# A change to a kernel

A Trainium2 kernel in raw Bass. Each change is traced through the code before it is run; then its result is given, and at the end why.

## The inputs

From the reference program:

~~~python
D_MODEL = 2048
BATCH = 1
SEQ = 256
DEPTH = 1
SSM_WIDTH = D_MODEL // 2
SSM_GROUP = 16
SSM_GROUPS = SSM_WIDTH // SSM_GROUP
SSM_STATE = 64
DT_MIN = 0.001
DT_MAX = 0.1
ATTN_HEADS = 8
HEAD_DIM = 128
ATTN_WIDTH = ATTN_HEADS * HEAD_DIM
MOBA_BLOCK = 256
MOBA_TOPK = 3
Q_BLOCK = 128
REL_BUCKETS = 32
REL_MAX_DIST = 128
D_FF = 4 * D_MODEL
N_MOD = 6
EPS = 1e-6
NEG_INF = -1e30
IN_WIDTH = SSM_WIDTH + 3 * ATTN_WIDTH + 2 * D_MODEL
NSA_WIDTH = D_MODEL // 2
NSA_HEADS = NSA_WIDTH // HEAD_DIM
NSA_KV_HEADS = max(1, NSA_HEADS // 4)
NSA_GROUP = NSA_HEADS // NSA_KV_HEADS
CMP_LEN = 32
CMP_STRIDE = 16
SLC_LEN = 64
N_SELECT = 16
FORCED_SCORE = 1e4
WINDOW = 512
WIN_BLOCK = 128
SLC_Q_CHUNK = 32
RNN_WIDTH = D_MODEL - NSA_WIDTH
RNN_BLOCKS = RNN_WIDTH // HEAD_DIM
RNN_BLOCK_DIM = RNN_WIDTH // RNN_BLOCKS
CONV_WIDTH = 4
LRU_C = 8.0
PEER_HEADS = 8
PEER_KEYS = 128
PEER_EXPERTS = PEER_KEYS * PEER_KEYS
PEER_TOPK = 16
PEER_DQ = 256
PEER_TOK_CHUNK = 128
ROPE_THETA = 10000.0
def setup_inputs(seed=0):
    out = dict(first_inputs(seed))
    for name, value in second_inputs(seed + 1).items():
        if name != "x":
            out[name + "_2"] = value
    return out
def setup_inputs(seed=0):
    import zlib
    import numpy as np
    out = dict(_drawn_inputs(seed))
    spreads = {}
    factors = {'rel_bias': 3.039,
     'norm_mix_g': 8.0,
     'ssm_a_re': 64.0,
     'ssm_a_im': 64.0,
     'ssm_log_dt': 64.0,
     'ssm_b_re': 64.0,
     'ssm_b_im': 64.0,
     'ssm_c_re': 64.0,
     'ssm_c_im': 64.0,
     'b_glu': 8.0,
     'norm_mlp_g': 5.101,
     'norm_mix_g_2': 6.627,
     'norm_ffn_g_2': 28.847,
     'q_norm_g_2': 8.0,
     'k_norm_g_2': 8.0,
     'cmp_pe_k_2': 185.983,
     'cmp_pe_v_2': 90.723,
     'gate_b_2': 6.156,
     'conv_b_2': 5.11,
     'lru_ba_2': 8.0,
     'lru_bi_2': 5.716,
     'out_g_attn_2': 58.659,
     'out_g_rnn_2': 67.644}
    for name, (base, spread) in spreads.items():
        noise = np.random.default_rng([zlib.crc32(name.encode()), seed]).standard_normal(out[name].shape)
        drawn = base * np.exp(spread * noise) if base else spread * noise
        out[name] = jnp.asarray(drawn.astype(out[name].dtype))
    for name, factor in factors.items():
        out[name] = (out[name] * factor).astype(out[name].dtype)
    return out
~~~

## The kernel

This version passes the check below. Parts that the changes do not touch are left out, as marked.

~~~python
from contextlib import ExitStack
import numpy as np
import concourse.bass as bass
from concourse import mybir
F32 = mybir.dt.float32
F32R = mybir.dt.float32r
I32 = mybir.dt.int32
U32 = mybir.dt.uint32
ALU = mybir.AluOpType
ACT = mybir.ActivationFunctionType
AX = mybir.AxisListType
P = 128
T = 256
D = 2048
# ... lines 15 to 19 left out
    at = 0
# ... lines 21 to 33 left out
RAW, HI, AHEAD = 6, 4, 3
PAN = {}
def _panels():
    at = 0
# ... lines 38 to 42 left out
        PAN[name] = at
        at += n
    return at
PANELS = _panels()
ORDER = list(range(PANELS))
HEAD = []
def _heads():
    at = PAN["qkv"]
    for h in range(8):
        HEAD.append(at)
        for i in range(3):
            for half in range(2):
                ORDER[at] = PAN["qkv"] + 16 * i + 2 * h + half
                at += 1
        if h == 0:
            first = at
            for n in range(8):
                ORDER[at] = PAN["qkv"] + 48 + n
                at += 1
# ... lines 62 to 72 stand in the diff
    ORDER[wq + 10:] = [keys, *range(wq + 10, wq + 32), keys, keys + 1]
    PAN["first_keys"], PAN["wq_rest"], PAN["keys"] = wq + 10, wq + 11, wq + 33
_choice()
STREAM = len(ORDER)
for _start in (PAN["u"], PAN["out"], PAN["ff"], PAN["xr"], PAN["out2"], PAN["wq"]):
    ORDER[_start:_start + 8] = [_start + i for i in (0, 2, 4, 6, 1, 3, 5, 7)]
# ... lines 79 to 86 left out
        self.engine, self.semaphore, self.n = engine, semaphore, 0
    def __call__(self, instruction, wait=True):
# ... lines 89 to 94 left out
GRP = {}
FREED = []
def _groups():
    at, count = 0, {"a": 0, "d": 0, "f": 0}
    for name, n, by in (
        ("u", 8, "a"), ("head0", 3, "a"), ("glu", 8, "a"), ("heads", 21, "a"), ("merge", 16, "d"), ("out", 16, "d"),
        ("ff1_0", 16, "f"), ("ff2_0", 16, "d"), ("ff1_1", 16, "f"), ("ff2_1", 16, "d"),
        ("ff1_2", 16, "f"), ("ff2_2", 16, "d"), ("ff1_3", 16, "f"), ("ff2_3", 16, "d"),
        ("in2", 37, "a"), ("out2", 16, "d"), ("wq", 16, "d"),
    ):
        GRP[name] = at
# ... lines 106 to 110 left out
def head_group(h):
    return GRP["head0"] if h == 0 else GRP["heads"] + 3 * (h - 1)
ADA_GROUPS, HALVES = 6, 4
# ... lines 114 to 117 left out
SC = float(P) ** -0.5
TWO_PI = (6.28125, 0.0019350051879882812, 3.0199159819e-07)
# ... lines 120 to 130 stand in the diff
    b -= 2
    return (min(64, 3 * max(b, 0) // 2), min(64, 3 * max(b + 1, 0) // 2))
# ... lines 133 to 138 left out
PLACES = [q % 12 if q < 48 else (0, 1, 2, 3, 10, 11)[q % 6] for q in range(64)]
# ... lines 140 to 143 left out
def _steps():
    dve, pe, of_half, out = 0, 0, {}, []
    for q in range(64):
# ... lines 147 to 149 left out
        else:
            dve += 1
            half = first_group(q)[0]
# ... lines 153 to 155 left out
STEPS = _steps()
BY_DVE = 64 - len(ON_PE)
def place_free(q):
    before = [r for r in range(q) if PLACES[r] == PLACES[q]]
# ... lines 160 to 176 left out
RELEASED = _released()
SLOT = [n % 2 if n < FIRST else (n - FIRST + 2) % SLOTS for n in range(4 * PICKS)]
USES = [SLOT[:n + 1].count(SLOT[n]) for n in range(4 * PICKS)]
# ... lines 180 to 186 stand in the diff
    for name, n in CON_N:
        CON[name] = (at, n)
        at += n
    return at
CONSTS = _consts()
SEMS = """
# ... lines 193 to 199 stand in the diff
"""
def constants():
    out = np.zeros((P, CONSTS), np.float32)
    def put(name, value):
        at, n = CON[name]
# ... lines 205 to 219 stand in the diff
    add, mul = np.zeros((P, 2, 16), np.float32), np.zeros((P, 2, 16), np.float32)
    for qc in range(2):
        for n in range(16):
            ok = (n < 15) & (16 * n + 31 <= qc * P + p)
            add[:, qc, n] = np.where(ok, 0.0, NEG)
            mul[:, qc, n] = ok
    put("cmp_add", add.reshape(P, 32))
    put("cmp_mul", mul.reshape(P, 32))
# ... lines 228 to 238 left out
    put("fold", np.tile(np.eye(32, dtype=np.float32), (4, 1)))
    return out
def build(nc, a):
    ctx = ExitStack()
    with ctx:
# ... lines 244 to 254 left out
        mix = sb("mix", [P, 2, T])
# ... lines 256 to 260 left out
        kcr = sb("kcr", [P, 2, 32])
# ... lines 262 to 266 left out
        with ExitStack() as over:
            raws_r = over.enter_context(nc.sbuf_tensor("raws_r", [P, RAW, 8, P], F32R))
        w_lo = [raws_r[:, i, :, :] for i in range(RAW)]
# ... lines 270 to 277 left out
        w_hi = [sb(f"w_hi{i}", [P, 8, P], F32R) for i in range(HI)]
        opa_both = sb("opa_both", [P, DC, 2, T], F32R)
        opa_hi, opa_lo = opa_both[:, :, 0, :], opa_both[:, :, 1, :]
        acts = sb("acts", [P, 32, T])
# ... lines 282 to 295 left out
        def flat(ap):
            return ap.rearrange("p a t -> p (a t)")
# ... lines 298 to 327 left out
        blk_both = [opb_flat[:, 2048 * i:2048 * i + 1920].rearrange("p (l x m) -> p l x m", l=32, x=2) for i in range(2)]
        turn_of = [acc16[:, 2 * i:2 * i + 2, :] for i in range(2)]
        v_tok2 = wide_b[:, 2, 0:1024].rearrange("p (k v d) -> p k v d", k=2, v=4)
        pct = wide_b[:, 3, :].rearrange("p (u q) -> p u q", u=16)
        turned = [acc16[0:60, 15, i * P:(i + 1) * P] for i in range(2)]
# ... lines 333 to 350 left out
        ps = ctx.enter_context(nc.psum_tensor("ps", [P, 8, 512], F32))
        S = {n: ctx.enter_context(nc.semaphore("s_" + n)) for n in SEMS.split()}
# ... lines 353 to 358 left out
        def cst(name):
            at, n = CON[name]
            return con[:, at:at + n]
        ident = cst("ident")
# ... lines 363 to 367 left out
        mean2, rs2 = [mix[:, :, :], sg[:, 0:2, :]], [rstd[:, :, :], sg[:, 2:4, :]]
        def modcol(v, n=DC, j=0):
            return mod[:, v * DC + j:v * DC + j + n]
        def wait_freed(engine, group):
            name, count = FREED[group]
            engine.wait_ge(S[name], count)
        block = ctx.enter_context(nc.Block())
        @block.sync
        def _(sp):
# ... lines 377 to 382 left out
            def load_a(q):
                if place_free(q):
                    name, count = place_free(q)
                    sp.wait_ge(S[name], count)
                half, k = first_group(q)
                sp.dma_start(place[PLACES[q]], a["ada"][HALVES * k + half]).then_inc(aland[PLACES[q]], 16)
            def load_first(p):
                name, count = STEPS[[q for q in range(64) if PLACES[q] == HALVES + p][-1]][:2]
# ... lines 391 to 435 left out
        def _(pe):
            def mm(out, lhs, rhs, start, stop):
                return nc.tensor.matmul(out, lhs, rhs, start=start, stop=stop)
            def panel(p, out, rhs, c0, first, last, ready=None):
                hi, lo = w_hi[p % HI], w_lo[p % RAW]
                pe.wait_ge(S["lo"], p + 1)
                for b in range(8):
                    if ready and c0 + b in ready[2]:
                        pe.wait_ge(S[ready[0]], ready[1] + ready[2][c0 + b] + 1)
                    mm(out, hi[:, b, :], rhs[0][:, c0 + b, :], first and b == 0, False)
                    mm(out, hi[:, b, :], rhs[1][:, c0 + b, :], False, False)
                    m = mm(out, lo[:, b, :], rhs[0][:, c0 + b, :], False, last and b == 7)
                m.then_inc(S["panel"], 1)
            def wide_panel(p, bank, both, c0, first, last, ready=None):
                hi, lo = w_hi[p % HI], w_lo[p % RAW]
# ... lines 451 to 462 left out
            opa, opb = (opa_hi, opa_lo), (opb_hi, opb_lo)
            def linear(p0, g0, rhs, groups=16, ready=None, beat=None, swapped=False, sums=None, between=None,
                       both=None):
                def half(j, x):
# ... lines 467 to 549 left out
            def direct_steps(q0, q1):
                for q in ON_PE:
                    if q0 <= q < q1:
                        half, k = first_group(q)
# ... lines 554 to 586 left out
            for g in range(8):
                wait_freed(pe, GRP["u"] + g)
# ... lines 589 to 709 left out
            wait_freed(pe, GRP["merge"] - 1)
# ... lines 711 to 718 left out
            for n in range(1, 16):
                wait_freed(pe, GRP["merge"] + n - 2)
# ... lines 721 to 728 left out
            wait_freed(pe, GRP["out"] - 2)
            linear(PAN["out"], GRP["out"], opa, ready=("op", 16, by(4)), beat=0, swapped=True, sums=plain_sums(4, 1),
                   both=opa_both)
            for q in range(4):
                linear(PAN["ff"] + 64 * q, GRP[f"ff1_{q}"], opa, ready=("op", 20, STARTS), beat=16 + 32 * q, swapped=q == 0,
                       both=opa_both)
                linear(PAN["ff"] + 64 * q + 32, GRP[f"ff2_{q}"], opb, ready=("hid", 16 * q, by(1)),
                       beat=32 + 32 * q, sums=double_sums(20, 2) if q == 3 else None, both=opb_both)
# ... lines 737 to 749 stand in the diff
                for b in range(8):
                    out = ps[:, 4 + b // 2, (b % 2) * T:(b % 2 + 1) * T]
                    mm(out, w_hi[p % 4][:, b, :], opb_hi[:, 8 + b, :], True, False)
                    mm(out, w_hi[p % 4][:, b, :], opb_lo[:, 8 + b, :], False, False)
                    m = mm(out, w_lo[p % RAW][:, b, :], opb_hi[:, 8 + b, :], False, True)
                m.then_inc(S["panel"], 1)
# ... lines 756 to 775 stand in the diff
            recurrent(0)
# ... lines 777 to 809 stand in the diff
            mm(ps[:, 2, 0:30], turned[0], ident[0:60, 0:30], True, False)
            mm(ps[:, 2, 0:30], turned[0], ident[0:60, 30:60], False, True).then_inc(S["kss"], 1)
            group(22)
            pe.wait_ge(S["vcc"], 1)
            for g in range(2):
                out = ps[0:15, 3, g * P:(g + 1) * P]
                mm(out, ident[0:60, 15 * g:15 * g + 15], turned[1], True, False)
                m = mm(out, ident[0:60, 30 + 15 * g:45 + 15 * g], turned[1], False, True)
            m.then_inc(S["vctp"], 1)
# ... lines 819 to 835 stand in the diff
            pe.wait_ge(S["zrot"], 5)
            for u in range(16):
                h, qc = u // 2, u % 2
                g = h // 4
                m = mm(ps[:, 3, 16 * u:16 * u + 15], acts[:, h, qc * P:(qc + 1) * P], kcn[:, 15 * g:15 * g + 15],
# ... lines 841 to 847 stand in the diff
            pe.wait_ge(S["zmean"], 5)
            wait_freed(pe, GRP["in2"] + 28)
            for v in range(4):
                for kc in range(2):
                    at = ((v % 2) * 2 + kc) * P
                    m = nc.tensor.transpose(ps[:, 2 + 2 * (v // 2), at:at + P], acts[:, 16 + v, kc * P:(kc + 1) * P],
                                            ident)
# ... lines 855 to 858 left out
            pe.wait_ge(S["zmean"], 6)
            pe.wait_ge(S["zrot"], 7)
# ... lines 861 to 905 left out
            linear(PAN["out2"], GRP["out2"], opb, ready=("yop", 0, by(2)), swapped=True, sums=plain_sums(52, 3),
                   both=opb_both)
            linear(PAN["wq"], GRP["wq"], opa, groups=4, ready=("op", 20 + 2 * PIECES, STARTS), swapped=True)
            def query(j):
                wait_freed(pe, GRP["wq"] + j - 4)
# ... lines 911 to 920 left out
            def key_scores(p, hps, c, b0):
                for hp in hps:
                    b = hp % 8
                    out = ps[:, b0 + hp // 4, (hp % 4) * P:(hp % 4 + 1) * P]
                    hi, lo = opb_hi[:, hp, c * P:(c + 1) * P], opb_lo[:, hp, c * P:(c + 1) * P]
# ... lines 926 to 932 left out
            pe.wait_ge(S["lo"], PAN["first_keys"] + 1)
            wait_freed(pe, GRP["wq"] + 3)
# ... lines 935 to 937 left out
            m.then_inc(S["panel"], 1)
            for j in range(5, 16):
                query(j)
            wait_freed(pe, GRP["wq"] + 15)
            pe.wait_ge(S["scc"], 2)
            pe.wait_ge(S["hfc"], 8)
            for x, hps in enumerate((range(4, 8), range(8, 16))):
                p = PAN["keys"] + x
                pe.wait_ge(S["lo"], p + 1)
                for c in range(2):
                    m = key_scores(p, hps, c, 4 * c)
                m.then_inc(S["panel"], 1)
# ... lines 950 to 968 left out
        def _(act):
            link = Chain(act, S["chain_a"])
            split_n = [0]
            def split_to(limit):
                for p in range(split_n[0], min(limit, STREAM)):
                    act.wait_ge(land[p % RAW], 16 * (BEFORE + p // RAW + 1))
                    if p >= HI:
                        act.wait_ge(S["panel"], p - HI + 1)
                    nc.scalar.activation(w_hi[p % HI][:, :, :].rearrange("p b n -> p (b n)"), raw[p % RAW],
                                         ACT.Copy).then_inc(S["hi"], 1)
                    split_n[0] = p + 1
            def take(p0, n, dst, swapped=False, between=None):
                for j in range(n):
                    done = halves(p0, j, swapped)[1] + 1
                    split_to(done + AHEAD)
                    act.wait_ge(S["panel"], done)
# ... lines 985 to 995 left out
            def square_row(group):
                def put(k):
                    wait_freed(act, group + k)
                    nc.scalar.activation(tmp[:, k, :], x_res[:, k, :], ACT.Square).then_inc(S["sq"], 1)
                return put
            def square_twice(group):
                def put(k):
                    wait_freed(act, group + k)
                    nc.scalar.activation(tmp[:, k, :], x_res[:, k, :], ACT.Square).then_inc(S["sq"], 1)
                    nc.scalar.activation(acts[:, k, :], x_res[:, k, :], ACT.Square,
                                         scale=col("norm_final_g", k)).then_inc(S["sq"], 1)
                return put
# ... lines 1008 to 1013 stand in the diff
                    s = slice(4 * j, 4 * j + 4)
                    nc.scalar.activation(tmp[:, s, :], x_res[:, s, :], ACT.Square).then_inc(S["sq"], 1)
                act.wait_ge(S["mean"], 1)
                inverse_root(rstd[:, 1, :], rstd[:, 0, :]).then_inc(S["rs"], 1)
# ... lines 1018 to 1023 left out
            def first_operand(shift):
                act.wait_ge(S["init"], 5)
                act.wait_ge(S["gn"], 1)
# ... lines 1027 to 1029 left out
            def operand(n, shift):
                act.wait_ge(S["gn"], n + 1)
# ... lines 1032 to 1038 left out
            def ready_root():
                link(nc.scalar.activation(stat[:, 4, 0:1], eps_t[:, 0:1], ACT.Abs_reciprocal_sqrt), wait=False)
# ... lines 1041 to 1062 left out
            act.wait_ge(S["ang"], 1)
# ... lines 1064 to 1081 left out
            nc.scalar.activation(mix[:, 0, :], ps[:, 1, 0:T], ACT.Copy).then_inc(S["k0c"], 1)
# ... lines 1083 to 1087 left out
            def take_head(h, i):
                p = HEAD[h] + 2 * i
                split_to(p + 2 + AHEAD)
                act.wait_ge(S["panel"], p + 2)
# ... lines 1092 to 1112 left out
            for n in range(8):
                split_to(PAN["glu"] + n + 1 + AHEAD)
                act.wait_ge(S["panel"], PAN["glu"] + n + 1)
# ... lines 1116 to 1135 left out
            def merged_high(j):
                wait_freed(act, GRP["merge"] + 4 * j + 3)
                s = slice(4 * j, 4 * j + 4)
                nc.scalar.activation(opa_hi[:, s, :], tmp[:, s, :], ACT.Copy).then_inc(S["nh"], 1)
            for n in range(16):
                base = PAN["merge"] + 6 * n
                for g in range(2):
                    split_to(base + 2 * g + 2 + AHEAD)
                    act.wait_ge(S["panel"], base + 2 * g + 2)
                    if g == 0:
                        wait_freed(act, GRP["merge"] + n - 2)
# ... lines 1147 to 1156 left out
            def hidden(q):
                for j in range(16):
                    done, n = halves(PAN["ff"] + 64 * q, j, q == 0)[1] + 1, 16 * q + j
                    split_to(done + AHEAD)
                    act.wait_ge(S["panel"], done)
                    if n >= 2:
                        act.wait_ge(S["hid"], n - 1)
                    nc.scalar.activation(mix[:, n % 2, :], ps[:, j % 4, T:2 * T], ACT.Copy).then_inc(S["fhalf"], 1)
# ... lines 1165 to 1167 left out
            def square_hidden(n):
# ... lines 1169 to 1171 left out
                nc.scalar.activation(opb_hi[:, n % 16, :], mix[:, n % 2, :], ACT.Copy).then_inc(S["ffc"], 1)
            for q in range(4):
                hidden(q)
                keep_up(PAN["ff"] + 64 * q + 32, 16, False, square_twice(GRP["ff2_3"]) if q == 3 else None)
            act.wait_ge(S["mean"], 2)
            nc.scalar.activation(sg[:, 1, :], sg[:, 0, :], ACT.Abs_reciprocal_sqrt, bias=eps_t[:, 1:2],
                                 scale=1.0 / D).then_inc(S["rs"], 1)
            row_root(3)
            operand(2, modcol(6))
# ... lines 1181 to 1194 stand in the diff
            def square(i):
                wait_freed(act, GRP["in2"] + (13, 15, 17, 19, 22, 24)[i])
                if i >= 2:
                    act.wait_ge(S["zss"], i - 1)
                A(square_of(i), acts[:, PAIRS[i]:PAIRS[i] + 2, :], ACT.Square).then_inc(S["zsq"], 1)
            def pair_root(k):
# ... lines 1201 to 1213 stand in the diff
            act.wait_ge(S["lsig"], 8)
            for k in range(8):
                link(A(r_buf[:, k, :], r_buf[:, k, :], ACT.Tanh, scale=sp4[:, k:k + 1]), wait=False)
            link.wait()
            A(q_buf, r_buf, ACT.Sqrt).then_inc(S["lsq"], 1)
# ... lines 1219 to 1228 left out
            pair_root(2)
            square(3)
# ... lines 1231 to 1246 stand in the diff
            pair_root(4)
            square(5)
# ... lines 1249 to 1269 left out
                A(acts[:, SQUARES[h], :], acts[:, h, :], ACT.Square).then_inc(S["ysq"], 1)
            for i in range(12):
# ... lines 1272 to 1278 stand in the diff
                        square_head((n - 10) // 4)
                if i == 10:
                    wait_freed(act, GRP["in2"] + 32)
                    A(acts[:, 28:32, :], acts[:, 28:32, :], ACT.Gelu).then_inc(S["lgel"], 1)
            wait_freed(act, GRP["in2"] + 36)
            A(acc16[:, 0:4, :], acc16[:, 0:4, :], ACT.Gelu).then_inc(S["lgel"], 1)
# ... lines 1285 to 1297 left out
            act.wait_ge(S["rnn"], 2)
# ... lines 1299 to 1310 left out
            def take_query(j):
                done = halves(PAN["wq"], j, True)[1] + 1 if j < 4 else query_panel(j) + 2
                split_to(done + AHEAD)
                act.wait_ge(S["panel"], done)
# ... lines 1315 to 1319 left out
            def take_scores(c, b, bank):
                u = 16 * c + 4 * b
                A(score[:, u:u + 4, :], ps[:, bank, :].rearrange("p (u k) -> p u k", u=4), ACT.Copy).then_inc(
# ... lines 1323 to 1329 left out
            act.wait_ge(S["panel"], PAN["first_keys"] + 1)
# ... lines 1331 to 1335 left out
            for b in range(1, 4):
                act.wait_ge(S["panel"], STREAM - (1 if b == 1 else 0))
# ... lines 1338 to 1358 left out
        def _(pool):
# ... lines 1360 to 1447 left out
            for beat, base, both in ((0, 4, False), (128, 20, True)):
                for k in range(POOLED):
                    first = 64 * (3 + (beat + k) // BEATS) + beat_ada((beat + k) % BEATS)[0]
                    for q in range(loaded, min(first + HALVES, 64 * ADA_GROUPS)):
                        load_a(q)
                    loaded = max(loaded, min(first + HALVES, 64 * ADA_GROUPS))
                    if k == 1:
                        pool.wait_ge(S["ss"], 1 if beat == 0 else 2)
# ... lines 1456 to 1461 stand in the diff
                ins = TT(sum_t[:, 1, :], first, acts[:, SQUARES[k], :], ALU.add)
                if k < 6:
# ... lines 1464 to 1466 left out
            pool.wait_ge(S["rnn"], 1)
# ... lines 1468 to 1470 left out
            for n in range(4 * PICKS):
# ... lines 1472 to 1475 left out
                if n == FIRST:
                    pool.wait_ge(S["panel"], STREAM)
                if BEFORE_IT[n] is not None:
                    name, count = RELEASED[BEFORE_IT[n]]
                    pool.wait_ge(S[name], count)
# ... lines 1481 to 1483 left out
        def _(dve):
# ... lines 1485 to 1488 left out
            def rest_to(limit):
                for p in range(rest_n[0], min(limit, STREAM)):
                    dve.wait_ge(S["hi"], p + 1)
                    TT(w_lo[p % RAW].rearrange("p b n -> p (b n)"), raw[p % RAW],
                       w_hi[p % HI][:, :, :].rearrange("p b n -> p (b n)").bitcast(F32),
                       ALU.subtract).then_inc(S["lo"], 1)
                    rest_n[0] = p + 1
# ... lines 1496 to 1521 left out
            def on_beat(b):
# ... lines 1523 to 1527 left out
                first, last = beat_ada(at)
# ... lines 1529 to 1552 left out
            def operand(n, r, shift):
# ... lines 1554 to 1563 left out
                dve.wait_ge(S["gn"], n + 1)
# ... lines 1565 to 1596 left out
            V.memset(mix[32:33, 1, 0:8], NEG).then_inc(S["init"], 1)
# ... lines 1598 to 1805 left out
                    V.tensor_tensor_reduce(p_buf[:, n % 4, 0:nk], ps[:, 4 + n % 2, 0:nk], cst("causal")[:, T - nk:T],
                                           -SC, 3e38, ALU.add, ALU.min, stat[:, 0, n:n + 1]).then_inc(S["sm"], 1)
# ... lines 1808 to 1837 left out
            for n in range(16):
                base = PAN["merge"] + 6 * n
                q0, q1 = (120 + 4 * n, 124 + 4 * n) if n < 2 else (128 + 5 * max(n - 3, 0), min(128 + 5 * max(n - 2, 0), 192))
# ... lines 1841 to 1853 left out
                for g in range(2):
                    dve.wait_ge(S["panel"], base + 5 + g)
                    dve.wait_ge(S["msig"], 2 * n + g + 1)
                    TT(mix[:, g, :], sg[:, 2 * (n % 2) + g, :], ps[:, 4 * (n % 2) + 2 + g, 0:T], ALU.mult).then_inc(
                        S["mterm"], 1)
                dve.wait_ge(S["mterm"], 2 * n + 2)
                TT(acts[:, 16 + n, :], mix[:, 0, :], mix[:, 1, :], ALU.add).then_inc(S["freed_d"], 1)
            operand_lo(3, 4)
            def add_gated(p0, gate, beat=None, swapped=False, late=None):
                for j in range(16):
# ... lines 1864 to 1867 left out
                    dve.wait_ge(S["panel"], done)
# ... lines 1869 to 1873 left out
            def next_gain(g_name, scale):
                return lambda: norm_gain(g_name, scale).then_inc(S["gn"], 1)
            def final_gain():
                link(norm_gain("norm_mix_g_2", modcol(7)))
                TT(gain[:, :], gain[:, :], col("norm_final_g", 0, DC), ALU.mult).then_inc(S["gn"], 1)
# ... lines 1879 to 1882 left out
            def hidden_lo(n):
                dve.wait_ge(S["ffc"], n + 1)
                TT(opb_lo[:, n % 16, :], mix[:, n % 2, :], opb_hi[:, n % 16, :].bitcast(F32), ALU.subtract).then_inc(
                    S["hid"], 1)
            for q in range(4):
                for j in range(16):
# ... lines 1889 to 1891 left out
                    TT(mix[:, n % 2, :], mix[:, n % 2, :], ps[:, j % 4, 0:T], ALU.add).then_inc(S["fsum"], 1)
# ... lines 1893 to 1914 left out
            def conv(half):
# ... lines 1916 to 1925 left out
                s_, d_ = slice(4 * half, 4 * half + 4), slice(8 + 4 * half, 12 + 4 * half)
                link(TS(opb_hi[:, d_, :], u_buf[:, s_, :], 1.0, None, ALU.mult))
                ins = TT(opb_lo[:, d_, :], u_buf[:, s_, :], opb_hi[:, d_, :].bitcast(F32), ALU.subtract)
                if half:
                    link.wait()
                    ins.then_inc(S["uop"], 1)
# ... lines 1932 to 1941 stand in the diff
                for g in range(2):
                    at = acts[:, c0 + g, :]
# ... lines 1944 to 1949 left out
                hi, lo = blk_both[x][:, :, 0, :], blk_both[x][:, :, 1, :]
                link(TS(hi, whole, 1.0, None, ALU.mult))
                return TT(lo, whole, hi.bitcast(F32), ALU.subtract)
            def mean_of(i):
                dve.wait_ge(S["zss"], i + 1)
                TS(flat(mean2[i % 2]), ps[:, 4 + i % 2, :], 1.0 / P, EPS, ALU.mult, ALU.add).then_inc(S["zmean"], 1)
            def scale_pair(k):
                dve.wait_ge(S["zrs"], k + 1)
                refine(rs2[k % 2], mean2[k % 2])
                z = acts[:, PAIRS[k]:PAIRS[k] + 2, :]
                g = col("q_norm_g_2") if k < 4 else col("k_norm_g_2", k - 3)
                STT(z, z, g, rs2[k % 2], ALU.mult, ALU.mult).then_inc(S["zy"], 1)
# ... lines 1962 to 1968 stand in the diff
                    dve.wait_ge(S["lsq"], 1)
                    link(TS(r_buf, r_buf, 1.0, None, ALU.add))
# ... lines 1971 to 1979 left out
                link(TS(r, r, 2.0, -1.0, ALU.mult, ALU.add))
            def scan(x):
# ... lines 1982 to 2034 stand in the diff
                S["kcd"], 1)
# ... lines 2036 to 2052 stand in the diff
            pc4 = pc.rearrange("p (h c) n -> p h c n", c=2)[:, :, :, 0:15]
            def mask4(name):
                m = cst(name).rearrange("p (c n) -> p c n", c=2)[:, :, 0:15]
                return m.unsqueeze(1).broadcast_to([P, 8, 2, 15])
            sc4 = ps[:, 3, 0:256].rearrange("p (h c n) -> p h c n", h=8, c=2)[:, :, :, 0:15]
# ... lines 2058 to 2064 stand in the diff
            link(V.tensor_reduce(cs[:, 0, :], pcx, AX.X, ALU.add))
            link(TS(cs[:, 1, :], cs[:, 0, :], 0.0, None, ALU.is_equal))
            link(TT(cs[:, 0, :], cs[:, 0, :], cs[:, 1, :], ALU.add))
            link(V.reciprocal(cs[:, 0, :], cs[:, 0, :]))
            dve.wait_ge(S["gtc"], 1)
            g0 = gate_t[:, :, :].rearrange("p c (h k) -> p h c k", k=3)[:, :, :, 0]
# ... lines 2071 to 2086 stand in the diff
                        take_out((n - 7) // 2)
                if i == 0:
                    decay(3)
                elif i == 1:
                    dve.wait_ge(S["lsig"], 16)
# ... lines 2092 to 2102 left out
                else:
                    link.wait()
                    dve.wait_ge(S["lgel"], 1)
                    TT(u_buf[:, 0:4, :], u_buf[:, 0:4, :], acts[:, 28:32, :], ALU.mult).then_inc(S["rnn"], 1)
            take_out(15)
            dve.wait_ge(S["lgel"], 2)
            TT(u_buf[:, 4:8, :], u_buf[:, 4:8, :], acc16[:, 0:4, :], ALU.mult).then_inc(S["rnn"], 1)
# ... lines 2110 to 2137 left out
            dve.wait_ge(S["rnn"], 2)
# ... lines 2139 to 2289 left out
def layout(i):
# ... lines 2291 to 2301 left out
    q, kc, vc, ks, vs, kw, vw, gl, xr, xg = np.split(
        w2, np.cumsum([1024, 256, 256, 256, 256, 256, 256, 24, 1024]), axis=1)
    gl = np.concatenate([gl, np.zeros((D, P - 24), np.float32)], 1)
# ... lines 2305 to 2319 left out
    def put(name, value):
        at, n = COL[name]
        cols[:value.shape[0], at:at + value.shape[1]] = value
# ... lines 2323 to 2359 left out
~~~

## The check

Each version is built for the chip and then run in the instruction-level simulator with its race detector on. The run must end, and the outputs must be finite and agree with the reference within bounds. A version can fail by a data race, a semaphore race, a deadlock, NaN or inf, wrong values, a read of memory that it has not written, or a refusal by the build. The simulator fills memory that was never written with NaN and refuses most reads of bytes that still belong to an earlier tile. The race detector takes semaphore waits and drains, with what follows from them, as order. Queue order serves between TensorE's matmuls and transposes, except in the row-tile case below; on another engine it does not order a compute instruction's write after an earlier compute instruction's read, whatever the distance. It also counts as data races, when nothing orders them, two engines on one PSUM bank and 32-partition quadrant, reads included; two matmuls from different row tiles of one tiling mode into one bank and quadrant; and two Pool instructions in which different Q7 cores both read or both write the same 16 partitions, the cores being counted from each operand's start partition. A wait on an engine's compute instruction covers its earlier compute instructions. Most reads of SBUF or PSUM bytes last written under another tensor's name are refused, padding included.

## Change 1, to the kernel above

~~~diff
--- before.py
+++ after.py
@@ -62,11 +62,25 @@
     PAN["glu"] = first
     HEAD.append(at)
 _heads()
+IN2_AT, CMP_AT, LRU_AT = {}, {}, {}
+CMP_AFTER = {16: (0,), 17: (1, 2), 18: (3, 4), 19: (5, 6), 20: (7,)}
 def _second():
-    at = PAN["xr"]
-    for first, n in ((0, 16), (34, 8), (32, 1), (66, 2), (33, 1), (68, 16), (58, 8), (42, 16), (16, 16)):
-        ORDER[at:at + n] = range(PAN["xr"] + first, PAN["xr"] + first + n)
+    xr = PAN["xr"]
+    at = xr
+    def put(first, n):
+        nonlocal at
+        ORDER[at:at + n] = range(xr + first, xr + first + n)
         at += n
+        return at - n
+    put(0, 16)
+    for n in range(8, 37):
+        first = (34 + 2 * (n - 8) if n < 12 else 66 + 2 * (n - 12) if n < 21 else 42 + 2 * (n - 21) if n < 29 else
+                 16 + 2 * (n - 29))
+        IN2_AT[n] = put(first, 2)
+        if n in (11, 12):
+            LRU_AT[n - 11] = put(21 + n, 1)
+        for j in CMP_AFTER.get(n, ()):
+            CMP_AT[j] = put(58 + j, 1)
 _second()
 def _choice():
     wq, keys = PAN["wq"], PAN["keys"]
@@ -120,11 +134,7 @@
 SQUARES = (8, 9, 14, 15, 16, 17, 18, 19)
 IN2_PLACES = (*range(20, 28), 8, 9, 14, 15, *range(8), None, 10, 11, 12, 13, 16, 17, 18, 19, 28, 29, 30, 31)
 def in2_bank(n):
-    return n % 4 if n < 21 else n % 2
-def in2_panel(n):
-    for name, first, count in (("xg", 29, 8), ("ksw", 21, 8), ("gl", 20, 1), ("q", 13, 7), ("q0", 12, 1), ("kv", 8, 4)):
-        if n >= first:
-            return PAN[name] + 2 * (n - first)
+    return n % 4 if n < 13 else n % 2
 PAIRS = (0, 2, 4, 6, 10, 12)
 BEATS = 48
 def beat_ada(b):
@@ -180,7 +190,7 @@
 BEFORE_IT = [max((m for m in range(n) if SLOT[m] == SLOT[n]), default=None) for n in range(4 * PICKS)]
 LN2 = (0.693359375, -2.12194440e-4)
 CON = {}
-CON_N = (("ident", P), ("swap", P), ("rope_cos", T), ("rope_sin", T), ("causal", 3 * P), ("cmp_add", 2 * 16),
+CON_N = (("ident", P), ("rope_cos", T), ("rope_sin", T), ("causal", 3 * P), ("cmp_add", 2 * 16),
          ("cmp_mul", 2 * 16), ("bucket", 384), ("iota16", 16), ("fold", 32))
 def _consts():
     at = 0
@@ -193,7 +203,7 @@
 small xload rload bload land0 land1 land2 land3 land4 land5 aland0 aland1 aland2 aland3 aland4 aland5 bland0 bland1 bland2 bland3 hi lo panel freed_a freed_d init sigc csl ada adan adaf part ypart rsq
 adaps adacol sq ss mean rs nt nh op chain_v chain_p chain_a par ang sin bf ab k0 k0c bt btc cs cx vmm wdone prod
 ymm yadd yg ghi glo gmul msig mterm hid fhalf fsum ffc line_ps line line_out bias vt vtc sc sm ex pn tp ptc pv ov
-uop gn zsq zss zmean zrs zy zsw zrot blkd lsig lsq lgel gsig rnn kcc ksq kss kmean krs kcd vcc vctp vctc
+uop gn zsq zss zmean zrs zy zsw0 zsw1 zrot blkd lsig lsq lgel gsig rnn kcc ksq kss kmean krs kcd vcc vctp vctc
 vtt2 vtc2 gtt gtc csc cmx cex cpn cpt ptct ysq yss yrs yy yhi yop hft hfc scc eix g1 gg used
 gat0 gat1 gat2 gat3 gat4 gat5 gat6 gat7
 gat8 gat9 gat10 gat11 gat12 gat13 used_p wgt gel diag padd tout xout store
@@ -205,15 +215,10 @@
         out[:value.shape[0], at:at + n] = value
     put("ident", np.eye(P, dtype=np.float32))
     half = P // 2
-    swap = np.zeros((P, P), np.float32)
-    for i in range(half):
-        swap[half + i, i] = -1.0
-        swap[i, half + i] = 1.0
-    put("swap", swap)
     freqs = (np.float32(10000.0) ** (-np.arange(half, dtype=np.float32) / np.float32(half))).astype(np.float32)
     ang = (np.arange(T, dtype=np.float32)[:, None] * freqs[None]).astype(np.float32)
     put("rope_cos", np.concatenate([np.cos(ang), np.cos(ang)], 1).T.astype(np.float32))
-    put("rope_sin", np.concatenate([np.sin(ang), np.sin(ang)], 1).T.astype(np.float32))
+    put("rope_sin", np.concatenate([-np.sin(ang), np.sin(ang)], 1).T.astype(np.float32))
     p = np.arange(P)
     m = np.arange(3 * P)
     put("causal", np.where(m[None] - P > p[:, None] + 0, NEG, 0.0).astype(np.float32)[:, :3 * P])
@@ -737,13 +742,13 @@
             linear(PAN["xr"], GRP["in2"], opa, 8, ready=("op", 20 + PIECES, STARTS), swapped=True)
             def part(n, x):
                 if x == 0:
-                    wait_freed(pe, GRP["in2"] + (n - 4 if n < 21 else n - 2))
-                panel(in2_panel(n) + x, ps[:, in2_bank(n), 0:T], opa, 8 * x, x == 0, x == 1)
+                    wait_freed(pe, GRP["in2"] + (n - 4 if n < 14 else n - 2))
+                panel(IN2_AT[n] + x, ps[:, in2_bank(n), 0:T], opa, 8 * x, x == 0, x == 1)
             def group(n):
                 part(n, 0)
                 part(n, 1)
             def recurrent(r):
-                p = PAN[f"lru{r}"]
+                p = LRU_AT[r]
                 pe.wait_ge(S["lo"], p + 1)
                 if r == 1:
                     pe.wait_ge(S["lsig"], 8)
@@ -756,20 +761,19 @@
             def square_sums(i):
                 pe.wait_ge(S["zsq"], i + 1)
                 mm(ps[:, 4 + i % 2, :], ones[:, :], flat(square_of(i)), True, True).then_inc(S["zss"], 1)
-            def swap_pair(k):
-                pe.wait_ge(S["zy"], k + 1)
-                mm(ps[:, 6 + k % 2, :], cst("swap"), flat(acts[:, PAIRS[k]:PAIRS[k] + 2, :]), True, True).then_inc(
-                    S["zsw"], 1)
-            def compress(x):
-                out = ps[0:60, 4 + x, 0:P]
-                for j in range(4):
-                    p = PAN["cmp"] + 4 * x + j
-                    pe.wait_ge(S["lo"], p + 1)
-                    for b in range(8):
-                        both = blk_both[x][:, 8 * j + b, :, :].rearrange("p x m -> p (x m)")
-                        mm(out, both, w_hi[p % 4][:, b, :], j + b == 0, False)
-                        m = mm(out, both, w_lo[p % RAW][:, b, :], False, j == 3 and b == 7)
-                    m.then_inc(S["panel"], 1)
+            def compress(i):
+                x, j, p = i // 4, i % 4, CMP_AT[i]
+                out = ps[0:60, 2 + x, 0:P]
+                pe.wait_ge(S["lo"], p + 1)
+                for b in range(8):
+                    both = blk_both[x][:, 8 * j + b, :, :].rearrange("p x m -> p (x m)")
+                    mm(out, both, w_hi[p % 4][:, b, :], j + b == 0, False)
+                    m = mm(out, both, w_lo[p % RAW][:, b, :], False, j == 3 and b == 7)
+                m.then_inc(S["panel"], 1)
+            def group_and_blocks(n):
+                group(n)
+                for i in CMP_AFTER[n]:
+                    compress(i)
             for n in range(8, 12):
                 group(n)
             pe.wait_ge(S["uop"], 1)
@@ -777,33 +781,21 @@
             group(12)
             recurrent(1)
             group(13)
-            pe.wait_ge(S["lsig"], 16)
-            mm(ps[:, 6, :], cst("swap"), flat(acts[:, 8:10, :]), True, True).then_inc(S["zsw"], 1)
             group(14)
             square_sums(0)
             group(15)
-            group(16)
+            pe.wait_ge(S["blkd"], 1)
+            wait_freed(pe, GRP["in2"] + 11)
+            group_and_blocks(16)
             square_sums(1)
-            pe.wait_ge(S["zrot"], 1)
-            swap_pair(0)
-            group(17)
-            group(18)
+            group_and_blocks(17)
+            group_and_blocks(18)
             pe.wait_ge(S["zmean"], 1)
             square_sums(2)
-            swap_pair(1)
-            group(19)
-            group(20)
+            group_and_blocks(19)
+            group_and_blocks(20)
             pe.wait_ge(S["zmean"], 2)
             square_sums(3)
-            pe.wait_ge(S["zrot"], 2)
-            swap_pair(2)
-            pe.wait_ge(S["blkd"], 1)
-            pe.wait_ge(S["zmean"], 3)
-            compress(0)
-            pe.wait_ge(S["zrot"], 3)
-            swap_pair(3)
-            pe.wait_ge(S["zmean"], 4)
-            compress(1)
             group(21)
             pe.wait_ge(S["kcc"], 1)
             wait_freed(pe, GRP["in2"] + 20)
@@ -819,17 +811,16 @@
             pe.wait_ge(S["ksq"], 1)
             mm(ps[:, 2, 0:30], ones[:, :], kcn2[:, 0:30], True, True).then_inc(S["kss"], 1)
             group(23)
+            pe.wait_ge(S["zmean"], 3)
             square_sums(4)
             pe.wait_ge(S["gsig"], 1)
-            pe.wait_ge(S["zrot"], 4)
             for qc in range(2):
                 m = nc.tensor.transpose(ps[:, 6, qc * P:(qc + 1) * P], acc16[:, 4, qc * P:(qc + 1) * P], ident)
             m.then_inc(S["gtt"], 1)
             group(24)
             group(25)
+            pe.wait_ge(S["zmean"], 4)
             square_sums(5)
-            pe.wait_ge(S["gtc"], 1)
-            swap_pair(4)
             group(26)
             pe.wait_ge(S["kcd"], 1)
             pe.wait_ge(S["vctc"], 1)
@@ -841,7 +832,6 @@
                        True, True)
             m.then_inc(S["csc"], 1)
             group(27)
-            swap_pair(5)
             group(28)
             group(29)
             pe.wait_ge(S["kmean"], 1)
@@ -1008,6 +998,8 @@
             def inverse_root(out, x):
                 link(nc.scalar.activation(out, x, ACT.Ln))
                 return nc.scalar.activation(out, out, ACT.Exp, scale=-0.5)
+            def near_root(out, x):
+                return nc.scalar.activation(out, x, ACT.Abs_reciprocal_sqrt)
             def first_root():
                 act.wait_ge(S["xload"], 16)
                 for j in range(4):
@@ -1181,14 +1173,14 @@
             A = nc.scalar.activation
             take(PAN["xr"], 8, lambda j: acts[:, 20 + j, :], True)
             def take_group(n):
-                p = in2_panel(n)
+                p = IN2_AT[n]
                 split_to(p + 2 + AHEAD)
                 act.wait_ge(S["panel"], p + 2)
                 place = IN2_PLACES[n] if n < 33 else None
                 dst = acts[:, place, :] if place is not None else acc16[:, 4 if n == 20 else n - 33, :]
                 A(dst, ps[:, in2_bank(n), 0:T], ACT.Copy).then_inc(S["freed_a"], 1)
             def gate_sigmoids(r, name, buf):
-                act.wait_ge(S["panel"], PAN[f"lru{r}"] + 1)
+                act.wait_ge(S["panel"], LRU_AT[r] + 1)
                 for k in range(8):
                     A(buf[:, k, :], ps[:, 4 + k // 2, (k % 2) * T:(k % 2 + 1) * T], ACT.Sigmoid,
                       bias=col(name, k)).then_inc(S["lsig"], 1)
@@ -1201,13 +1193,13 @@
                 act.wait_ge(S["zmean"], k + 1)
                 if k >= 2:
                     act.wait_ge(S["zy"], k - 1)
-                inverse_root(rs2[k % 2], mean2[k % 2]).then_inc(S["zrs"], 1)
+                near_root(rs2[k % 2], mean2[k % 2]).then_inc(S["zrs"], 1)
             for n in range(8, 12):
                 take_group(n)
-            split_to(PAN["lru0"] + 1 + AHEAD)
+            split_to(LRU_AT[0] + 1 + AHEAD)
             gate_sigmoids(0, "lru_ba_2", r_buf)
             take_group(12)
-            split_to(PAN["lru1"] + 1 + AHEAD)
+            split_to(LRU_AT[1] + 1 + AHEAD)
             gate_sigmoids(1, "lru_bi_2", i_buf)
             take_group(13)
             square(0)
@@ -1231,16 +1223,15 @@
             take_group(20)
             wait_freed(act, GRP["in2"] + 20)
             A(acc16[:, 4, :], acc16[:, 4, :], ACT.Sigmoid, bias=col("gate_b_2")).then_inc(S["gsig"], 1)
-            split_to(PAN["cmp"] + 4)
+            split_to(IN2_AT[21] + AHEAD)
             pair_root(3)
-            split_to(PAN["ksw"])
-            split_to(PAN["ksw"] + 2 + AHEAD)
+            split_to(IN2_AT[21] + 2 + AHEAD)
             act.wait_ge(S["kcc"], 2)
             A(kcn2[:, 0:30], kcn[:, 0:30], ACT.Square).then_inc(S["ksq"], 1)
             take_group(21)
             take_group(22)
             act.wait_ge(S["kmean"], 1)
-            inverse_root(kcr[:, 1, 0:30], kcr[:, 0, 0:30]).then_inc(S["krs"], 1)
+            near_root(kcr[:, 1, 0:30], kcr[:, 0, 0:30]).then_inc(S["krs"], 1)
             square(4)
             take_group(23)
             take_group(24)
@@ -1272,7 +1263,7 @@
                 if i % 2:
                     take_group(31 + i // 2)
                 else:
-                    split_to(in2_panel(31 + i // 2) + 1 + AHEAD)
+                    split_to(IN2_AT[31 + i // 2] + 1 + AHEAD)
                 for n in range(3 * i, 3 * i + 3):
                     attend(n)
                     if n >= 10 and n % 4 == 2:
@@ -1456,6 +1447,16 @@
                     add_square(base, k, both)
             for q in range(loaded, 64 * ADA_GROUPS):
                 load_a(q)
+            wait_freed(pool, GRP["in2"] + 9)
+            for n in range(7):
+                c, t = (8, mix[:, :, :]) if n == 0 else (PAIRS[n - 1], turn_of[(n - 1) % 2])
+                if n:
+                    pool.wait_ge(S["zy"], n)
+                if n >= 3:
+                    pool.wait_ge(S["zrot"], n - 1)
+                for x in range(2):
+                    nc.gpsimd.dma_start(t[64 - 64 * x:128 - 64 * x, :, :],
+                                        acts[64 * x:64 * x + 64, c:c + 2, :]).then_inc(S[f"zsw{n % 2}"], 16)
             for k in range(1, 7):
                 pool.wait_ge(S["ysq"], k + 1)
                 first = acts[:, SQUARES[0], :] if k == 1 else sum_t[:, 1, :]
@@ -1932,10 +1933,10 @@
                 else:
                     link(ins)
             cosb, sinb = (cst(x).unsqueeze(1).broadcast_to([P, 2, T]) for x in ("rope_cos", "rope_sin"))
-            def rotate(c, bank, n, t):
+            def rotate(c, n, t):
                 z = acts[:, c:c + 2, :]
-                dve.wait_ge(S["zsw"], n + 1)
-                link(TT(t, ps[:, bank, :].rearrange("p (a t) -> p a t", a=2), sinb, ALU.mult), wait=False)
+                dve.wait_ge(S[f"zsw{n % 2}"], 32 * (n // 2 + 1))
+                link(TT(t, t, sinb, ALU.mult), wait=False)
                 link(TT(z, z, cosb, ALU.mult))
                 TT(z, z, t, ALU.add).then_inc(S["zrot"], 1)
             def turn_blocks(x, c0, pe_name):
@@ -1962,7 +1963,7 @@
             def turn_pair(k):
                 if k >= 2:
                     dve.wait_ge(S["zrot"], k)
-                rotate(PAIRS[k], 6 + k % 2, k + 1, turn_of[k % 2])
+                rotate(PAIRS[k], k + 1, turn_of[k % 2])
             halves8 = [slice(4 * i, 4 * i + 4) for i in range(2)]
             def decay(k):
                 if k == 0:
@@ -1982,53 +1983,52 @@
                 for k in range(4 * x, 4 * x + 4):
                     link(V.tensor_tensor_scan(u_buf[:, k, :], r_buf[:, k, :], q_buf[:, k, :], 0.0, ALU.mult, ALU.add),
                          wait=False)
-            xr, kv, q, gl, cmp, ksw, xg = (PAN[name] for name in ("xr", "kv", "q", "gl", "cmp", "ksw", "xg"))
-            rest_to(xr + 9 + AHEAD)
+            def keep(n):
+                rest_to(IN2_AT[n] + AHEAD)
+            rest_to(PAN["xr"] + 9 + AHEAD)
             wait_freed(dve, GRP["in2"] + 3)
             conv(0)
-            rest_to(kv + AHEAD)
+            keep(8)
             wait_freed(dve, GRP["in2"] + 7)
             conv(1)
-            rest_to(q + 2 + AHEAD)
-            rotate(8, 6, 0, mix[:, :, :])
+            keep(14)
+            rotate(8, 0, mix[:, :, :])
             dve.wait_ge(S["zrot"], 1)
             link(turn_blocks(0, 8, "cmp_pe_k_2"))
-            rest_to(q + 4 + AHEAD)
+            keep(15)
             mean_of(0)
             wait_freed(dve, GRP["in2"] + 11)
             turn_blocks(1, 14, "cmp_pe_v_2").then_inc(S["blkd"], 1)
             dve.wait_ge(S["blkd"], 1)
-            rest_to(q + 6 + AHEAD)
+            keep(16)
             scale_pair(0)
-            rest_to(q + 8 + AHEAD)
+            keep(17)
             mean_of(1)
+            keep(18)
+            scale_pair(1)
             turn_pair(0)
-            rest_to(q + 10 + AHEAD)
-            scale_pair(1)
-            rest_to(q + 12 + AHEAD)
+            keep(19)
             mean_of(2)
+            dve.wait_ge(S["panel"], CMP_AT[3] + 1)
+            TS(turned[0], ps[0:60, 2, 0:P], 1.0, None, ALU.mult).then_inc(S["kcc"], 1)
+            keep(20)
+            scale_pair(2)
             turn_pair(1)
-            rest_to(q + 14 + AHEAD)
-            scale_pair(2)
-            rest_to(gl + 2 + AHEAD)
+            keep(21)
             mean_of(3)
+            dve.wait_ge(S["panel"], CMP_AT[7] + 1)
+            TS(turned[1], ps[0:60, 3, 0:P], 1.0, None, ALU.mult).then_inc(S["vcc"], 1)
+            rest_to(IN2_AT[21] + 1 + AHEAD)
+            scale_pair(3)
             turn_pair(2)
-            rest_to(cmp + 2 + AHEAD)
-            scale_pair(3)
-            rest_to(cmp + 4 + AHEAD)
+            rest_to(IN2_AT[22] + AHEAD)
             turn_pair(3)
-            dve.wait_ge(S["panel"], cmp + 4)
-            TS(turned[0], ps[0:60, 4, 0:P], 1.0, None, ALU.mult).then_inc(S["kcc"], 1)
-            rest_to(cmp + 8 + AHEAD)
-            dve.wait_ge(S["panel"], cmp + 8)
-            TS(turned[1], ps[0:60, 5, 0:P], 1.0, None, ALU.mult).then_inc(S["vcc"], 1)
-            rest_to(ksw + 2 + AHEAD)
             dve.wait_ge(S["kss"], 1)
             TS(kcn[:, 0:30], ps[:, 2, 0:30], 1.0, None, ALU.mult).then_inc(S["kcc"], 1)
-            rest_to(ksw + 4 + AHEAD)
+            rest_to(IN2_AT[23] + AHEAD)
             dve.wait_ge(S["kss"], 2)
             TS(kcr[:, 0, 0:30], ps[:, 2, 0:30], 1.0 / P, EPS, ALU.mult, ALU.add).then_inc(S["kmean"], 1)
-            rest_to(ksw + 5 + AHEAD)
+            rest_to(IN2_AT[23] + 1 + AHEAD)
             dve.wait_ge(S["krs"], 1)
             refine(kcr[:, 1, 0:30], kcr[:, 0, 0:30])
             STT(kcn[:, 0:30], kcn[:, 0:30], col("k_norm_g_2", 0), kcr[:, 1, 0:30], ALU.mult, ALU.mult).then_inc(
@@ -2036,17 +2036,17 @@
             dve.wait_ge(S["vctp"], 1)
             TS(vct[0:15], ps[0:15, 3, 0:2 * P].rearrange("p (g d) -> p g d", g=2), 1.0, None,
                ALU.mult).then_inc(S["vctc"], 1)
-            rest_to(ksw + 6 + AHEAD)
+            rest_to(IN2_AT[24] + AHEAD)
             mean_of(4)
             dve.wait_ge(S["gtt"], 1)
             TS(gate_t[:, :, :], ps[:, 6, 0:2 * P].rearrange("p (c g) -> p c g", c=2)[:, :, 0:24], 1.0, None,
                ALU.mult).then_inc(S["gtc"], 1)
-            rest_to(ksw + 8 + AHEAD)
+            rest_to(IN2_AT[25] + AHEAD)
             scale_pair(4)
-            rest_to(ksw + 10 + AHEAD)
+            rest_to(IN2_AT[26] + AHEAD)
             mean_of(5)
             turn_pair(4)
-            rest_to(ksw + 12 + AHEAD)
+            rest_to(IN2_AT[27] + AHEAD)
             scale_pair(5)
             dve.wait_ge(S["csc"], 1)
             pcx = pc[:, :, 0:15]
@@ -2058,7 +2058,7 @@
             link(TT(pc4, sc4, mask4("cmp_add"), ALU.add))
             link(V.tensor_reduce(cs[:, 0, :], pcx, AX.X, ALU.max))
             TT(pcx, pcx, cs[:, 0, :].unsqueeze(2).broadcast_to([P, 16, 15]), ALU.subtract).then_inc(S["cmx"], 1)
-            rest_to(ksw + 14 + AHEAD)
+            rest_to(IN2_AT[28] + AHEAD)
             turn_pair(5)
             dve.wait_ge(S["cex"], 1)
             link(TT(pc4, pc4, mask4("cmp_mul"), ALU.mult))
@@ -2071,16 +2071,16 @@
             link(TT(cs[:, 2, :].rearrange("p (h c) -> p h c", c=2), cs[:, 0, :].rearrange("p (h c) -> p h c", c=2),
                     g0, ALU.mult))
             TT(pcx, pcx, cs[:, 2, :].unsqueeze(2).broadcast_to([P, 16, 15]), ALU.mult).then_inc(S["cpn"], 1)
-            rest_to(xg + 2 + AHEAD)
+            rest_to(IN2_AT[30] + AHEAD)
             decay(0)
             decay(1)
-            rest_to(xg + 4 + AHEAD)
+            rest_to(IN2_AT[31] + AHEAD)
             decay(2)
             def unit_gate(n):
                 at = 3 * (n // 4) + 1 + n % 2
                 return gate_t[:, n // 2 % 2, at:at + 1]
             for i in range(12):
-                rest_to(xg + 5 + i + AHEAD)
+                rest_to(IN2_AT[31] + 1 + i + AHEAD)
                 for n in range(3 * i, 3 * i + 3):
                     attend(n, unit_gate)
                     if n >= 7 and n % 2:
~~~

### Trace

1. The hunks in order.
- `_second`: fills `IN2_AT`, `LRU_AT`, `CMP_AT` and spreads the eight compression panels among groups 16 to 20.
- `in2_bank` uses two banks from n = 13; `in2_panel` goes.
- `swap` leaves the constants, and `rope_sin` gets a minus on its first half.
- `zsw` becomes `zsw0`, `zsw1`.
- PE: `part`, `recurrent`, `compress` (banks 2, 3), swap matmuls out, several waits moved or dropped.
- ACT: `near_root`, new split limits.
- Pool: fourteen DMAs into `mix` and `turn_of`.
- DVE: `rotate`, the `keep` limits, new order of pairs and of `kcc`/`vcc` copies.

2. Panel order, as offsets from `PAN["xr"]`. Sixteen first. Groups 8 to 11 sit at 16, 18, 20, 22, `LRU_AT[0]` = 24, group 12 at 25, `LRU_AT[1]` = 27, groups 13 to 16 at 28, 30, 32, 34, cmp0 36, group 17 at 37, cmp1 and cmp2 at 39 and 40, group 18 at 41, cmp3 and cmp4 at 43 and 44, group 19 at 45, cmp5 and cmp6 at 47 and 48, group 20 at 49, cmp7 51, group 21 at 52, group 29 at 68, group 36 at 82. The sources are 34.., 32, 66.., 33, 68.., 58.., 42.., 16.., each used once, 84 in all. PE consumes exactly this order, so `S["panel"]` counts match.

3. Banks 0 and 1. Group 12 is in bank 0, 13 in bank 1, 14 in bank 0. Group 13 waits freed 9, the last user of bank 1; group 14 waits freed 12, the last of bank 0; group 15 waits 13. The `n < 14` edge is right.

4. Compression banks. Banks 2 and 3 last held groups 10 and 11; `wait_freed(pe, GRP["in2"] + 11)` precedes compress(0). Start is at j = b = 0 for i = 0 and i = 4; stop at i = 3 and 7. Matmuls interleaved between the pieces go to banks 0, 1, 4, so no other start flag clears the partial sums. DVE copies bank 2 after `CMP_AT[3] + 1`, bank 3 after `CMP_AT[7] + 1`. PE rewrites bank 2 after `kcc`, bank 3 after `vcc`.

5. Dropped `lsig` 16 wait. Could square_sums(0) write bank 4 while ACT reads gates there? It waits `zsq` 1; `square(0)` follows `gate_sigmoids(1)` on ACT, and a wait on a compute instruction covers earlier compute instructions of the engine. Closed. The bank 6 gate transpose waits `gsig`, later still on ACT. Its reader DVE is covered before attention by `zrot` 7, since `turn_pair(5)` follows `gtc`; the V transposes before it use banks 2 and 4 only.

6. square_sums reuse. i = 2 waits `zmean` 1, i = 3 waits 2, i = 4 waits 3, i = 5 waits 4: each is the DVE read of the same bank two pairs before.

7. Rotation values. The old matmul gave out[i] = -z[64+i], out[64+i] = z[i]. The DMAs with x = 0 put z[0:64] in t[64:128], x = 1 put z[64:128] in t[0:64]; the sign is in `rope_sin`. Same product. The operands are SBUF to SBUF, contiguous along the row, with equal shapes [64, 2, 256], and partition moves are legal for DMA.

8. Semaphore counts. n = 0 wants zsw0 32, n = 1 zsw1 32, n = 2 zsw0 64, n = 3 zsw1 64, n = 6 zsw0 128. Two DMAs of 16 give 32 per turn. The Trainium skill's DMA page warns that transfers in flight sharing a semaphore may satisfy a wait early. n = 2 is issued after `zy` 2, and `scale_pair(1)` follows rotate 0 on DVE, so n = 0 was complete. n = 3 waits `zrot` 2, n = 4 `zrot` 3, n = 6 `zrot` 5: each comes after the previous wait on its semaphore. The pair within one n is waited only by its full 32. Closed.

9. Buffers of the DMAs. n = 3 overwrites `turn_of[0]`, last read by rotate 1, which is `zrot` 2. n = 4 overwrites `turn_of[1]` after `zrot` 3. Sources: acts 8:10 come from groups 8 and 9, covered by freed 9; pair k by `zy` k+1. DVE overwrites z only after both DMAs land. First use of `turn_of[0]` is after `zy` 1, on DVE itself, which covers earlier DVE work in `acc16`. First use of `mix` is after freed 9, which follows the operands and hence the feed-forward uses. The inner lines of `conv(1)` are left out; the printed ones name only `u_buf` and `opb`.

10. `mix` is also `mean2[0]`. `mean_of(0)` writes it after `dve.wait_ge(S["zrot"], 1)`. `mean_of(2)` follows scale_pair(0)'s read, with linked waits of scale_pair(1) and turn_pair(0) between. ACT's read is covered by `zrs`. `mean_of(3)` is similar on `sg[:, 0:2, :]`.

11. Deadlock, early. keep(14) wants splits to 32, made by take_group(13). keep(15) wants 34, made by take_group(14). Group 16 waits `blkd`, which needs zss 1 and freed 11, both past. keep(16) wants 36, given by take_group(15), whose split of 36 needs panel 32. compress(0) needs lo of 36: provided.

12. Deadlock, middle. keep(17) wants 39; take_group(16) stops at 38, so ACT must be in take_group(17) before `mean_of(1)`. Would pair_root(1) stand in front? ACT lines 1219 to 1228 are left out, so their order is not printed. They hold ten lines between `lsq` and pair_root(2): six groups, two squares and two roots fit, and the printed pattern (root 2 and square(3) after group 19) puts pair_root(1) after group 17. keep(18) wants 43, from take_group(18), past pair_root(1), which has `zmean` 2. keep(19) wants 47, from take_group(19); its split of 47 needs panel 43, cmp3, whose rest is done. `mean_of(2)` then frees pair_root(2).

13. Deadlock, late. keep(20) wants 51, from take_group(20), after pair_root(2) and square(3). keep(21) wants 54, from `split_to(IN2_AT[21] + AHEAD)`, placed before pair_root(3). `mean_of(3)` needs square_sums(3) after cmp7 at 51, rest done. Then 55 and 56 come from the next split; 56 needs panel 52, rest done. From group 22 the limits equal the old ones.

14. Pool order. n = 6 needs `zy` 6 and `zrot` 5, neither of which needs Pool's later `ysq` work. The loads before it belong to beats ending with the feed-forward.

15. `near_root` is one instruction on a positive argument (EPS added), followed by `refine`. Its output buffer is free by `zy` k-1. For `kcr` the `kmean` wait stands. Accuracy is restored by the same refinement; the earlier norm also uses this function.

16. `turn_blocks(0)` no longer follows recurrent(1) through the swap matmul. `blk_both` covers flat 0 to 3968, chunks 0 to 7 if the view is the interleaved one as for `opa_both`; recurrent reads chunks 8 and up. The view line is left out; nothing printed contradicts it.

17. No fault is found. The riskiest new access is the Pool DMA into `mix` and `turn_of`, closed by `wait_freed(pool, GRP["in2"] + 9)` and the `zrot` n-1 wait. The remaining risk is in unprinted lines: the ACT order of step 12, `conv`, and the `opb` view. The forecast is a pass.

Verdict before the run: it passes the check (chance of passing: 79 in 100).

### Result

The version passed the check. It also gave the right result on a Trainium2 chip.

## Why change 1 passed

A near version failed with a semaphore race:

~~~text
SemaphoreRace: Pool (I-20707) increments semaphore 193:s_zsw from 64 to 80 and is not ordered after DVE (I-26597)'s wait for it >= 64, which can be met by Pool (I-20704) (incremented it to 48), Pool (I-20705) (incremented it to 64) and also by Pool (I-20705) (incremented it to 64) and this update: on hardware the wait may pass after either.
~~~

From that version to this one:

~~~diff
--- before.py
+++ after.py
@@ -204,5 +204,5 @@
 adaps adacol sq ss mean rs nt nh op chain_v chain_p chain_a par ang sin bf ab k0 k0c bt btc cs cx vmm wdone prod
 ymm yadd yg ghi glo gmul msig mterm hid fhalf fsum ffc line_ps line line_out bias vt vtc sc sm ex pn tp ptc pv ov
-uop gn zsq zss zmean zrs zy zsw zrot blkd lsig lsq lgel gsig rnn kcc ksq kss kmean krs kcd vcc vctp vctc
+uop gn zsq zss zmean zrs zy zsw0 zsw1 zrot blkd lsig lsq lgel gsig rnn kcc ksq kss kmean krs kcd vcc vctp vctc
 vtt2 vtc2 gtt gtc csc cmx cex cpn cpt ptct ysq yss yrs yy yhi yop hft hfc scc eix g1 gg used
 gat0 gat1 gat2 gat3 gat4 gat5 gat6 gat7
@@ -1457,5 +1457,5 @@
                 for x in range(2):
                     nc.gpsimd.dma_start(t[64 - 64 * x:128 - 64 * x, :, :],
-                                        acts[64 * x:64 * x + 64, c:c + 2, :]).then_inc(S["zsw"], 16)
+                                        acts[64 * x:64 * x + 64, c:c + 2, :]).then_inc(S[f"zsw{n % 2}"], 16)
             for k in range(1, 7):
                 pool.wait_ge(S["ysq"], k + 1)
@@ -1936,5 +1936,5 @@
             def rotate(c, n, t):
                 z = acts[:, c:c + 2, :]
-                dve.wait_ge(S["zsw"], 32 * (n + 1))
+                dve.wait_ge(S[f"zsw{n % 2}"], 32 * (n // 2 + 1))
                 link(TT(t, t, sinb, ALU.mult), wait=False)
                 link(TT(z, z, cosb, ALU.mult))
~~~

The tightest place is the turn count of the Pool copies. Pool issues n = 2 after `pool.wait_ge(S["zy"], n)`, that is `zy` 2. But `scale_pair(1)` stands before `turn_pair(0)` on DVE, so at that moment DVE may not have passed rotate 1's wait.

The near version had one `zsw` and `dve.wait_ge(S["zsw"], 32 * (n + 1))`. Rotate 1 waited for 64, and n = 2's first copy raised the count from 64 to 80. The message names exactly that wait and increment. With n = 2 in flight, its increments could help meet the wait meant for n = 1. The race rule comes from the message; the DMA page supports it, advising one semaphore per in-flight slot.

Here `S[f"zsw{n % 2}"]` puts n = 2 on `zsw0`. The last wait there is rotate 0's for 32, which precedes `scale_pair(0)` and so `zy` 1. From n = 3, `pool.wait_ge(S["zrot"], n - 1)` proves rotate n - 2 finished, hence the previous wait on the same semaphore. The same `zrot` wait protects `turn_of` from being overwritten while read.

The trace in hindsight. Step 8 decided it: it pairs the reuses of `zsw0` and `zsw1` at n = 2, 3, 4 and 6 with the earlier wait, and those counts recount correctly. It leaves out n = 5, which waits `zrot` 4 and so comes after rotate 3's wait on `zsw1`.

Step 4 is false in "Matmuls interleaved between the pieces go to banks 0, 1, 4": `square_sums(1)` stands between compress(0) and compress(1) and writes `4 + i % 2`, bank 5. The banks are 0, 1, 4 and 5; banks 2 and 3 stay untouched.

Step 12 guessed the left-out ACT order, step 16 the left-out `opb` view; steps 9 and 14 lean on unprinted `conv` and beat lines, step 15 on the unprinted `refine`. The pass settles that these bring no failure in the simulator, and the chip run gave right values.

To carry over. When a matmul result is replaced by DMA copies counted on a semaphore, check for each new copy that the consumer's previous wait on that same semaphore, or every increment which that wait counts, is already proven passed; if copies run one turn ahead, alternate two semaphores.
